# A change to a kernel

A Trainium2 kernel in Tile. Each change is traced through the code before it is run; then its result is given, and at the end why.

## The inputs

From the reference program:

~~~python
D_MODEL = 1024
BATCH = 1
SEQ = 1024
DEPTH = 1
CHUNK = 64
N_META = 16
META_PAD = CHUNK - N_META
A_HEADS = 6
A_DK = 64
A_DV = 64
A_WIDTH = A_HEADS * A_DV
B_HEADS = 6
B_HEADDIM = 64
B_WIDTH = B_HEADS * B_HEADDIM
B_GROUPS = 2
B_DSTATE = 128
B_CONV = 4
B_CONV_DIM = B_WIDTH + 2 * B_GROUPS * B_DSTATE
C_GROUPS = 16
C_GROUP_CH = 16
C_WIDTH = C_GROUPS * C_GROUP_CH
C_STATE = 64
D_MIX = A_WIDTH + B_WIDTH + C_WIDTH
D_FF = 4 * D_MODEL
SPLITS = (A_WIDTH, A_WIDTH, A_WIDTH, A_WIDTH, B_WIDTH, B_CONV_DIM, B_HEADS, C_WIDTH)
D_IN = sum(SPLITS)
ALPHA = (2 * DEPTH) ** 0.25
BETA = (8 * DEPTH) ** -0.25
LN_EPS = 1e-5
RMS_EPS = 1e-6
S5_MAX_RE = -1e-4
kernel_name = 'hybrid_hgrn2_ssd_s5_deepnorm'
_first_inputs = setup_inputs
_narrow_inputs = setup_inputs
~~~

The reference program's inputs, by name, type and shape:

~~~text
x: float32 [1, 1024, 1024]
meta_tokens: float32 [16, 1024]
w_in: float32 [1, 1024, 3078]
hgrn_lb_logits: float32 [1, 384]
hgrn_norm_w: float32 [1, 64]
m2_conv_w: float32 [1, 4, 896]
m2_conv_b: float32 [1, 896]
m2_dt_bias: float32 [1, 6]
m2_a_log: float32 [1, 6]
m2_d: float32 [1, 6]
m2_norm_w: float32 [1, 384]
s5_a_re: float32 [1, 16, 64]
s5_a_im: float32 [1, 16, 64]
s5_log_dt: float32 [1, 16]
s5_b_re: float32 [1, 16, 64, 16]
s5_b_im: float32 [1, 16, 64, 16]
s5_c_re: float32 [1, 16, 16, 64]
s5_c_im: float32 [1, 16, 16, 64]
s5_d: float32 [1, 256]
s5_glu_w: float32 [1, 256, 256]
s5_glu_b: float32 [1, 256]
w_out: float32 [1, 1024, 1024]
ln1_g: float32 [1, 1024]
ln1_b: float32 [1, 1024]
w_mlp_in: float32 [1, 1024, 4096]
w_mlp_out: float32 [1, 4096, 1024]
ln2_g: float32 [1, 1024]
ln2_b: float32 [1, 1024]
~~~

## The kernel

This version passes the check below. Parts that the changes do not touch are left out, as marked.

~~~python
from contextlib import ExitStack
import concourse.bass as bass
import concourse.tile as tile
from concourse import mybir
from concourse._compat import with_exitstack
F32 = mybir.dt.float32
F32R = mybir.dt.float32r
I32 = mybir.dt.int32
AF = mybir.ActivationFunctionType
ALU = mybir.AluOpType
AX = mybir.AxisListType
PSUM = bass.MemoryType.PSUM
DRAM = bass.MemoryType.DRAM
D = 1024
SEQ = 1024
META = 16
T = SEQ + META
KD = D // 128
DFF = 4096
# ... lines 20 to 23 left out
NCH = SEQ // 128
SL = 8
SJ = T // SL
# ... lines 27 to 43 left out
    for _ in range(3):
# ... lines 45 to 52 left out
def tile_trunk(ctx, tc, xT, x_tok, w_vdt, w_ch, w_out, w_mi, w_mo, glu_w, pack, kconst,
               ln_gb, out, dbg=None):
    nc = tc.nc
    V, S, G, PE = nc.vector, nc.scalar, nc.gpsimd, nc.tensor
    dbg = dbg or {}
    def dump(name, ap):
        if name in dbg:
            nc.sync.dma_start(out=dbg[name], in_=ap)
    def tt(e, out, a, b, op):
        e.tensor_tensor(out=out, in0=a, in1=b, op=op)
    def mul(e, out, a, b):
        e.tensor_tensor(out=out, in0=a, in1=b, op=ALU.mult)
    def add(e, out, a, b):
        e.tensor_tensor(out=out, in0=a, in1=b, op=ALU.add)
# ... lines 67 to 69 left out
        V.scalar_tensor_tensor(out=out, in0=a, scalar=s, in1=b, op0=op0, op1=op1)
# ... lines 71 to 75 left out
    def split(hi, lo, src, ehi="act"):
        if ehi == "act":
            S.copy(hi, src)
        else:
            V.tensor_copy(hi, src)
        sub(V, lo, src, hi.bitcast(F32))
    def mm3(out, wh, wl, xh, xl, start, stop):
        PE.matmul(out, wh, xh, start=start, stop=False)
        PE.matmul(out, wh, xl, start=False, stop=False)
        PE.matmul(out, wl, xh, start=False, stop=stop)
    const = ctx.enter_context(tc.tile_pool(name="const", bufs=1))
    small = ctx.enter_context(tc.tile_pool(name="small", bufs=2))
    dram = ctx.enter_context(tc.tile_pool(name="dram", bufs=1, space=DRAM))
    pk = const.tile([128, NPACK], F32, name="pk")
    kc = const.tile([128, 834], F32, name="kc")
    def pc(name, *dims):
        o, w = POFF[name]
        a = pk[:, o:o + w]
        if dims:
            a = a.rearrange("p (a b) -> p a b", a=dims[0])
        return a
    ident = kc[:, 0:128]
    tri_le = kc[:, 128:256]
# ... lines 99 to 103 left out
    def rsqrt(out, x, n):
# ... lines 105 to 108 left out
        ts(V, i.bitcast(I32), x.bitcast(I32), 1, op0=ALU.logical_shift_right)
        ts(V, out.bitcast(I32), i.bitcast(I32), -1.0, float(0x5F3759DF), ALU.mult, ALU.add)
        ts(V, h, x, -0.5)
        for _ in range(3):
# ... lines 113 to 115 left out
    def load_h(src):
        raw = wpool.tile([128, 512], F32, tag="raw", name="raw", bufs=4)
        nc.sync.dma_start(out=raw, in_=src)
        hi = wpool.tile([128, 512], F32R, tag="hi", name="hi")
        lo = wpool.tile([128, 512], F32R, tag="lo", name="lo")
        split(hi, lo, raw)
        return hi, lo
    def load_w(src):
        return [load_h(src[:, 512 * j:512 * j + 512]) for j in range(2)]
    def kslices(w):
        return [[p.rearrange("p (k m) -> p k m", k=4)[:, k] for p in h] for h in w for k in range(4)]
    wctx = ExitStack()
    wpool = wctx.enter_context(tc.tile_pool(name="w", bufs=4))
    xs_ctx = ExitStack()
    xpool = xs_ctx.enter_context(tc.tile_pool(name="x", bufs=1))
    xh = xpool.tile([128, KD, T], F32R, name="xh")
# ... lines 132 to 146 stand in the diff
    wvl = wv.tile([128, KD, 390], F32R, name="wvl")
    ps0 = st0.enter_context(tc.tile_pool(name="ps0", bufs=8, space=PSUM))
    pv = {t: ps0.tile([128, 512], F32, tag="pv", name="pv") for t in range(1, 9)}
    for k in range(KD):
        wr = wv.tile([128, 390], F32, tag="wvr", name="wvr", bufs=2)
        nc.sync.dma_start(out=wr, in_=w_vdt[:, k, :])
        xr = wv.tile([128, T], F32, tag="xr", name="xr", bufs=2)
# ... lines 154 to 157 left out
        split(wvh[:, k], wvl[:, k], wr)
        split(xh[:, k], xl[:, k], xr)
        for t in range(1, 9):
            c0, n = tok(t)
            mm3(pv[t][:, 0:390], xh[:, k, c0:c0 + n], xl[:, k, c0:c0 + n],
                wvh[:, k], wvl[:, k], k == 0, k == KD - 1)
    for t in range(1, 9):
        S.copy(vt[t], pv[t][:, 0:384])
        V.tensor_copy(mb_small[:, t, :], pv[t][:, 384:390])
    p0 = ps0.tile([128, 512], F32, tag="pv", name="pv")
    for k in range(KD):
        mm3(p0[0:META, 0:390], xh[:, k, 0:META], xl[:, k, 0:META], wvh[:, k], wvl[:, k],
            k == 0, k == KD - 1)
# ... lines 171 to 176 stand in the diff
        return psG.tile([128, 512], F32, tag="g", name="pg")
    def pm(tag, bufs):
        return psM.tile([128, 512], F32, tag=tag, name="pm_" + tag, bufs=bufs)
# ... lines 180 to 185 left out
    def gemm_ch(j, blocks, evac):
        w = kslices(load_w(w_ch[j]))
        for c0, n in blocks:
            ps = pg()
            for k in range(KD):
                mm3(ps[:, :n], w[k][0], w[k][1], xh[:, k, c0:c0 + n], xl[:, k, c0:c0 + n],
                    k == 0, k == KD - 1)
            evac(ps[:, :n], c0, n)
    u_d = dram.tile([2, 128, SL, SJ], F32, name="u_d")
    y_d = dram.tile([2, 128, SL, SJ], F32, name="y_d")
    mixA_d = dram.tile([128, 3, SEQ], F32, name="mixA_d")
    mixC_d = dram.tile([128, 2, SEQ], F32, name="mixC_d")
    def exp_small(out, x):
        k = spool.tile([128, 8], F32, name="ex_k", tag="ex_k")
        r = spool.tile([128, 8], F32, name="ex_r", tag="ex_r")
# ... lines 201 to 208 left out
        ts(V, out, out, 1.0, op0=ALU.add)
# ... lines 210 to 212 left out
    def s5_params():
        n8 = lambda nm: spool.tile([128, 8], F32, name=nm)
        are, aim, ldt = pc("are"), pc("aim"), pc("ldt")
        lre, dt, xr, ang = n8("lre"), n8("s5dt"), n8("xr5"), n8("ang")
        mag, th, om, em1 = n8("mag"), n8("th5"), n8("om5"), n8("em1")
        kq, r, s2, sn, cm1, cs = n8("kq"), n8("r5"), n8("s2"), n8("sn"), n8("cm1"), n8("cs")
        lr, li, nr, den, sre, sim, t0 = n8("lr"), n8("li"), n8("nr"), n8("den"), n8("sre"), n8("sim"), n8("t05")
        ts(V, lre, are, S5_MAX_RE, op0=ALU.min)
# ... lines 221 to 224 left out
        S.activation(out=th, in_=xr, func=AF.Tanh, scale=0.5)
# ... lines 226 to 235 left out
        S.activation(out=s2, in_=r, func=AF.Sin, scale=0.5)
        S.activation(out=sn, in_=r, func=AF.Sin)
        stt(cm1, s2, -2.0, s2, ALU.mult, ALU.mult)
        ts(V, cs, cm1, 1.0, op0=ALU.add)
# ... lines 240 to 270 left out
    def bc(a, shape, axes):
        for ax in axes:
            a = a.unsqueeze(ax)
        return a.to_broadcast(shape)
    S5T = {}
    def s5_small():
        cs, sn, mag, lr, li, sre, sim = s5_params()
        tmp = [spool.tile([128, 128], F32, name=f"cts{i}") for i in range(2)]
        sh = [128, 8, 16]
# ... lines 280 to 306 left out
    def s5_tables(ct):
        i4 = slice(4 * ct, 4 * ct + 4)
        tg = [spool.tile([128, 576], F32, tag=f"ctg{i}", name=f"ctg{i}") for i in range(2)]
        er = spool.tile([128, 4, SJ + 1], F32, tag="er", name="er")
        ei = spool.tile([128, 4, SJ + 1], F32, tag="ei", name="ei")
# ... lines 312 to 316 left out
        while m < SJ:
            n = min(m, SJ - m)
            shp = [128, 4, n]
            cmul(V, er[:, :, m + 1:m + n + 1], ei[:, :, m + 1:m + n + 1], er[:, :, 1:n + 1], ei[:, :, 1:n + 1],
                 er[:, :, m:m + 1].to_broadcast(shp), ei[:, :, m:m + 1].to_broadcast(shp), [4, n], tg)
# ... lines 322 to 324 left out
        wt = spool.tile([128, 2, 4, 8, 16], F32, tag="bufA", name="wt")
        cmul(V, wt[:, 0], wt[:, 1], bc(S5T["bbr"][:, i4], sh4, [2]), bc(S5T["bbi"][:, i4], sh4, [2]),
             bc(pwr[:, :, 0:8], sh4, [3]), bc(pwi[:, :, 0:8], sh4, [3]), [4, 8, 16], tg)
        sh5 = [128, 4, 9, 16]
        cpr = spool.tile(sh5, F32, tag="cpr", name="cpr")
        cpn = spool.tile(sh5, F32, tag="cpn", name="cpn")
        cre, cim, ncr = pc("cre", 8)[:, i4], pc("cim", 8)[:, i4], S5T["ncr"][:, i4]
        cmul(V, cpr, None, bc(cre, sh5, [2]), bc(cim, sh5, [2]), bc(pwr, sh5, [3]), bc(pwi, sh5, [3]), [4, 9, 16], tg)
        cmul(V, cpn, None, bc(ncr, sh5, [2]), bc(cim, sh5, [2]), bc(pwi, sh5, [3]), bc(pwr, sh5, [3]), [4, 9, 16], tg)
        return dict(er=er, ei=ei, cpr=cpr, cpn=cpn, wt=wt)
    def s5_weights(ct, K):
        wt, cpr, cpn = K["wt"], K["cpr"], K["cpn"]
        W = spool.tile([128, 4, 2, 128], F32, tag="W5", name="W5")
        for i2 in range(2):
            ps = p_tr()
            for a in range(2):
                for ri in range(2):
                    o = (a * 2 + ri) * 128
                    PE.transpose(ps[:, o:o + 128], wt[:, ri, 2 * i2 + a].rearrange("p s c -> p (s c)"), ident)
            S.copy(W[:, 2 * i2:2 * i2 + 2].rearrange("p a r n -> p (a r n)"), ps)
        Tz = spool.tile([128, 8, 128], F32, tag="Tz", name="Tz")
        for g2 in range(2):
            KS = spool.tile([16, 4, 240], F32, tag="bufC", name="KS")
            V.memset(KS[:, :, 0:112], 0.0)
            ps = p_o()
            q0 = 64 * g2
            for i in range(4):
                for n, (l, r) in enumerate(((S5T["bbr"], cpr), (S5T["bbi"], cpn))):
                    PE.matmul(ps[0:16, i * 128:(i + 1) * 128], l[q0:q0 + 64, 4 * ct + i, :],
                              r[q0:q0 + 64, i, 0:8, :].rearrange("p s c -> p (s c)"),
# ... lines 355 to 369 stand in the diff
        ta = spool.tile([128, 2, 4, SJ], F32, tag="bufA", name="ta5")
        tb = spool.tile([128, 2, 4, SJ], F32, tag="bufC", name="tb5")
        for i in range(4):
            ps = p_sc()
            for ri in range(2):
                for g2 in range(2):
                    PE.matmul(ps[64 * g2:64 * g2 + 64, ri * SJ:(ri + 1) * SJ],
                              W[:, i, ri, 64 * g2:64 * g2 + 64], U[:, 2 * i + g2, :],
                              start=True, stop=True, skip_group_check=True)
            v = ps[:, 0:2 * SJ].rearrange("p (r j) -> p r j", r=2)
            sh = [128, 2, SJ]
            mul(V, ta[:, :, i], v, bc(er[:, i, 1:SJ + 1], sh, [1]))
            mul(V, tb[:, :, i], v, bc(ei[:, i, 1:SJ + 1], sh, [1]))
# ... lines 383 to 385 left out
        for ri in range(2):
            for i in range(4):
                V.tensor_tensor_scan(out=z[:, ri, i], data0=S5T["rho"][:, 4 * ct + i:4 * ct + i + 1].to_broadcast([128, SJ]),
# ... lines 389 to 392 left out
        tg = [spool.tile([128, 576], F32, tag=f"ctg{i}", name=f"ctg{i}") for i in range(2)]
        cmul(V, X[:, 0, :, 1:SJ], X[:, 1, :, 1:SJ], z[:, 0, :, 0:n], z[:, 1, :, 0:n],
             er[:, :, 1:SJ], ei[:, :, 1:SJ], [4, n], tg)
        Y = spool.tile([128, 8, SJ], F32, tag="bufC", name="Y5")
        for gs in ((0, 2, 4), (1, 3, 5), (6,), (7,)):
            ps = p_o()
            for a, g in enumerate(gs):
                i, q0 = g // 2, 64 * (g % 2)
                o = ps[:, a * SJ:(a + 1) * SJ]
                PE.matmul(o, K["Tz"][:, g, :], U[:, g, :], start=True, stop=False, skip_group_check=True)
                for ri, nm in enumerate(("cpr", "cpn")):
                    PE.matmul(o, K[nm][q0:q0 + 64, i, 1:9, :].rearrange("p s c -> p (s c)"),
                              X[q0:q0 + 64, ri, i, :], start=False, stop=(ri == 1), skip_group_check=True)
# ... lines 406 to 416 stand in the diff
        ts(V, p, p, 0.044715, 1.0, ALU.mult, ALU.add)
        mul(V, p, p, y)
        S.activation(out=p, in_=p, func=AF.Tanh, scale=GELU_C)
        stt(y, p, 1.0, y, ALU.add, ALU.mult)
# ... lines 421 to 427 stand in the diff
                ps = p_o()
                js = slice(2 + 64 * tb, 2 + 64 * tb + 64)
                pv_ = ps.rearrange("p (t j) -> p t j", t=SL)
                for ci in range(2):
                    PE.matmul(pv_, gw[:, ci, 128 * co:128 * co + 128], g2[ci][:, :, js],
                              start=(ci == 0), stop=(ci == 1))
                sg = sp2.tile([128, 512], F32, tag="glus", name="glus")
# ... lines 435 to 441 stand in the diff
            S.copy(dst[:, c0:c0 + n], ps)
        return f
    def ev_u(uch):
        def f(ps, c0, n):
# ... lines 446 to 452 stand in the diff
    for ct in range(2):
        uch = sp2.tile([128, SL, SJ], F32, tag="uch", name="uch")
        gemm_ch(ct, TB3, ev_u(uch))
        if ct == 0:
            s5_weights(0, K5)
            U = s5_in(0, uch)
            y0 = lambda: s5_half(0, K5, U)
    gemm_ch(2, TB3, ev_to(zf[:, 0]))
    g2 = [y0()]
    gemm_ch(3, TB3, ev_to(zf[:, 1]))
    K5 = s5_tables(1)
    s5_weights(1, K5)
    U = s5_in(1, uch)
    gemm_ch(4, TB3, ev_to(zf[:, 2]))
    g2.append(s5_half(1, K5, U))
    for ct in range(3):
        gemm_ch(5 + ct, TB2, ev_to(qr[:, ct]))
    s5_glu(g2)
# ... lines 471 to 477 stand in the diff
        lbl = pc("lbl")
        mx = const.tile([128, 3], F32, name="lbmx")
        ex = const.tile([128, 3], F32, name="lbex")
# ... lines 481 to 483 left out
        S.activation(out=ex, in_=ex, func=AF.Exp)
# ... lines 485 to 489 left out
    St = hw.tile([128, 3, 64], F32, name="St")
    HB = []
    for i in range(2):
        hb = dict(A=hw.tile([128, 3, 2, 128], F32, name=f"A{i}"), B=hw.tile([128, 3, 128], F32, name=f"B{i}"),
                  QK=hw.tile([128, 3, 128], F32, name=f"QK{i}"), P=hw.tile([128, 6, 128], F32, name=f"P{i}"),
                  F={h: hw.tile([128, 3, 128 // h], F32, name=f"F{h}_{i}") for h in (1, 2, 4, 8, 16, 32, 64, 128)})
        G.memset(hb["A"][0:64, :, 1, :], 0.0)
        G.memset(hb["A"][64:128, :, 0, :], 0.0)
        G.memset(hb["P"], 0.0)
        HB.append(hb)
    hms = slice(0, 64), slice(64, 128)
    def hg_gates(hb, c0, n):
        z = zf[:, :, c0:c0 + n]
        s1 = hw.tile([128, 3, 128], F32, tag="sg1", name="sg1", bufs=2)
        s2 = hw.tile([128, 3, 128], F32, tag="sg2", name="sg2", bufs=2)
        S.activation(out=s1[:, :, :n], in_=z, func=AF.Sigmoid)
        S.activation(out=s2[:, :, :n], in_=z, func=AF.Sigmoid, scale=-1.0)
        for ct in range(3):
            stt(hb["F"][1][:, ct, :n], s2[:, ct, :n], lb[:, ct:ct + 1], s1[:, ct, :n], ALU.mult, ALU.add)
            ts(G, hb["B"][:, ct, :n], s2[:, ct, :n], oml[:, ct:ct + 1], 0.0, ALU.mult, ALU.add)
    def hg_decay(hb, h, n, with_a):
# ... lines 511 to 513 left out
        if with_a:
            for hh, e in ((1, G), (0, V)):
                Av = hb["A"][hms[hh], :, hh, :n].rearrange("p c (b two l) -> p c b two l", two=2, l=h)[:, :, :, 1, :]
                mul(e, Av, Av, F[hms[hh], :, :, 0:1].to_broadcast([64, 3, nb, h]))
        mul(V, Bv[:, :, :, 0, :], Bv[:, :, :, 0, :], F[:, :, :, 1:2].to_broadcast([128, 3, nb, h]))
        mul(V, hb["F"][2 * h][:, :, :nb], F[:, :, :, 0], F[:, :, :, 1])
    def hg_keys(hb, n):
        ps = p_tr()
        for ct in range(3):
            PE.transpose(ps[0:n, ct * 128:ct * 128 + 128], hb["B"][:, ct, 0:n], ident)
# ... lines 524 to 527 left out
        ps = p_tr()
        for ct in range(3):
# ... lines 530 to 540 left out
        ps = hg_state_mm(kd, vt[0], META)
        V.tensor_copy(St, ps)
    def hg_prep(c):
# ... lines 544 to 546 left out
        q = qr[:, :, c0:c0 + 128]
        sq = hw.tile([128, 3, 128], F32, tag="sq1", name="sq1")
        S.activation(out=sq, in_=q, func=AF.Sigmoid)
        mul(G, sq, sq, q)
        for hh in range(2):
            mul(V, hb["A"][hms[hh], :, hh, :], sq[hms[hh]], hb["F"][1][hms[hh]])
        mul(G, hb["QK"], sq, hb["B"])
    def hg_level(c, h):
        hb = HB[c % 2]
        nbc = 64 // h
        ps = p_sc()
        for ct in range(3):
            Av = hb["A"][:, ct].rearrange("p g (b two l) -> p g b two l", two=2, l=h)[:, :, :, 1, :]
            PE.matmul(ps[:, ct * 128:ct * 128 + 128].rearrange("p (g b l) -> p g b l", g=2, l=h),
# ... lines 561 to 563 left out
        if h >= 32:
            for b in range(nbc):
                rows = slice(2 * h * b, 2 * h * b + h)
                S.copy(dst[rows, :, b], src[rows, :, b])
        else:
            lv = h.bit_length() - 1
            m = km[:, lv * 64:lv * 64 + 64].unsqueeze(1).to_broadcast([128, 6, 64])
            V.copy_predicated(dst, m.rearrange("p h (b l) -> p h b l", l=h), src)
        hg_decay(hb, h, 128, True)
    def hg_out(c):
# ... lines 574 to 576 left out
        for ct in range(3):
            PE.matmul(po[:, 384 + 2 * ct:386 + 2 * ct], hb["QK"][:, ct], ind2, start=(ct == 0), stop=False,
                      skip_group_check=True)
        for h in range(6):
            o = po[:, h * 64:h * 64 + 64]
            PE.matmul(o, hb["P"][:, h, :], v[:, h * 64:h * 64 + 64], start=False, stop=False, skip_group_check=True)
            PE.matmul(o, hb["A"][:, h // 2, h % 2, :], St[:, h // 2, :], start=False, stop=(h == 5),
                      skip_group_check=True)
        kd = hg_keys(hb, 128)
        ps = hg_state_mm(kd, v, 128)
        for ct in range(3):
            stt(St[:, ct], St[:, ct], hb["F"][128][:, ct, 0:1], ps[:, ct], ALU.mult, ALU.add)
        dg = small.tile([128, 6], F32, tag="dg", name="dg")
        S.copy(dg, po[:, 384:390])
        o = hw.tile([128, 6, 64], F32, tag="o", name="o", bufs=2)
        mul(G, o, v.rearrange("p (h v) -> p h v", h=6), bc(dg, [128, 6, 64], [2]))
# ... lines 593 to 599 stand in the diff
        ms = small.tile([128, 6], F32, tag="ms", name="ms")
        rs = small.tile([128, 6], F32, tag="rs", name="rs")
        V.tensor_reduce(out=ms, in_=sq, axis=AX.X, op=ALU.add)
        ts(V, ms, ms, 1.0 / 64, RMS_EPS, ALU.mult, ALU.add)
        rsqrt(rs, ms, 6)
        mul(V, o, o, bc(rs, [128, 6, 64], [2]))
        pt = p_tr()
        of = o.rearrange("p h v -> p (h v)")
        for ct in range(3):
            PE.transpose(pt[:, ct * 128:ct * 128 + 128], of[:, ct * 128:ct * 128 + 128], ident)
        mul(V, sgc, pt[:, 0:384].rearrange("p (c t) -> p c t", c=3), sgc)
        nc.sync.dma_start(out=mixA_d[:, :, c * 128:c * 128 + 128], in_=sgc)
        dump(f"mixA{c}", sgc)
    sg_d = dram.tile([128, 3, SEQ], F32, name="sg_d")
    sz_d = dram.tile([128, 3, SEQ], F32, name="sz_d")
    xb_d = dram.tile([128, 7, T], F32, name="xb_d")
    hnw = pc("hnw")
    def ev_silu(dst, w):
        def f(ps, c0, n):
            sg = stg.tile([128, 512], F32, tag="sig", name="sig")
            S.activation(out=sg[:, :n], in_=ps, func=AF.Sigmoid)
            stt(sg[:, :n], sg[:, :n], w, ps, ALU.mult, ALU.mult)
            nc.sync.dma_start(out=dst[:, c0 - META:c0 - META + n], in_=sg[:, :n])
        return f
    convw, convb = pc("convw", 7), pc("convb")
    def proj_xbc(ct):
        raw = stg.tile([128, T + 3], F32, tag="craw", name="craw", bufs=1)
        V.memset(raw[:, 0:3], 0.0)
        gemm_ch(14 + ct, TB3, ev_to(raw[:, 3:T + 3]))
        cv = stg.tile([128, T], F32, tag="cv", name="cv", bufs=1)
        S.activation(out=cv, in_=raw[:, 0:T], func=AF.Identity, scale=convw[:, ct, 0:1], bias=convb[:, ct:ct + 1])
        for w in range(1, 4):
            stt(cv, raw[:, w:w + T], convw[:, ct, w:w + 1], cv, ALU.mult, ALU.add)
        sg = raw[:, 0:T]
        S.activation(out=sg, in_=cv, func=AF.Sigmoid)
        mul(G, cv, cv, sg)
# ... lines 636 to 639 left out
    def hg_unit(c, j):
# ... lines 641 to 646 left out
        else:
            hg_norm(c, outs.pop(c))
    for st in range(LAG * (NCH - 1) + 10):
        units.append([(lambda c=c, j=st - LAG * c: hg_unit(c, j)) for c in range(NCH) if 0 <= st - LAG * c < 10])
    tiles = [lambda ct=ct: gemm_ch(8 + ct, TB2, ev_silu(sg_d[:, ct], hnw)) for ct in range(3)]
# ... lines 652 to 654 left out
    for j, tl in enumerate(tiles):
        tl()
        want = len(units) * (j + 1) // len(tiles)
        while done < want:
            for f in units[done]:
                f()
            done += 1
    wk.close()
    hg.close()
# ... lines 664 to 673 stand in the diff
        x, e, s, w, q, dA = f48("mx"), f48("me"), f48("msx"), f48("mw"), f48("mq"), f48("dA")
        sh = [128, 9, 6]
        add(V, x.rearrange("p (c h) -> p c h", c=9), mb_small, bc(pc("dtb"), sh, [1]))
        S.activation(out=e, in_=x, func=AF.Abs)
        S.activation(out=e, in_=e, func=AF.Exp, scale=-1.0)
        ts(V, q, e, 2.0, op0=ALU.add)
        V.reciprocal(q, q)
        mul(V, s, e, q)
        mul(V, w, s, s)
        ts(V, q, w, 1.0 / 15)
        for c in (13, 11, 9, 7, 5, 3):
            stt(q, q, 1.0 / c, w, ALU.add, ALU.mult)
        stt(q, q, 1.0, s, ALU.add, ALU.mult)
        ts(V, q, q, 2.0)
        stt(x, x, 0.0, q, ALU.max, ALU.add)
        ae = const.tile([128, 6], F32, name="ae")
        S.activation(out=ae, in_=pc("alog"), func=AF.Exp)
        ts(V, ae, ae, -1.0)
        mul(V, dA.rearrange("p (c h) -> p c h", c=9), x.rearrange("p (c h) -> p c h", c=9), bc(ae, sh, [1]))
        ps = p_o()
        ea, ds, el = f48("ea"), f48("ds"), f48("el")
        for j, (l, o) in enumerate(((tri_le, ea), (tri_gt, ds), (ones_m, el))):
            PE.matmul(ps[:, 64 * j:64 * j + 48], l, dA[:, 6:54], start=(j == 0), stop=False, skip_group_check=True)
        PE.matmul(ps[0:META, 256:262], tri_gt[0:META, 0:META], dA[0:META, 0:6], start=False, stop=True,
                  skip_group_check=True)
        for j, o in enumerate((ea, ds, el)):
            S.activation(out=o[:, 6:54], in_=ps[:, 64 * j:64 * j + 48], func=AF.Exp)
        S.activation(out=ds[0:META, 0:6], in_=ps[0:META, 256:262], func=AF.Exp)
        dh = const.tile([128, 54], F32R, name="dAh")
        dl = const.tile([128, 54], F32, name="dAl")
        V.tensor_copy(dh, dA)
        sub(V, dl, dA, dh.bitcast(F32))
        gth = const.tile([128, 128], F32R, name="gth")
        V.tensor_copy(gth, tri_gt)
        m54.update(dt=x, ea=ea, ds=ds, el=el, dh=dh, dl=dl, gth=gth)
# ... lines 709 to 715 stand in the diff
        for j in range(2):
            PE.transpose(p2[0:n, j * 128:j * 128 + 128], xb[:, 3 + j, 0:n], ident)
        xs = mb.tile([128, 6, 64], F32, tag="xs", name="xs", bufs=2)
        S.copy(xs[0:n].rearrange("p h v -> p (h v)"), p1[0:n, 0:384])
        bt = mb.tile([128, 256], F32, tag="bt", name="bt")
        S.copy(bt[0:n], p2[0:n, 0:256])
        sh = [n, 6, 64]
        xd = mb.tile([128, 6, 64], F32, tag="xd", name="xd", bufs=2)
        xe = mb.tile([128, 6, 64], F32, tag="xe", name="xe")
        mul(V, xd[0:n], xs[0:n], bc(col("dt", c)[0:n], sh, [2]))
        mul(G, xe[0:n], xd[0:n], bc(col("ds", c)[0:n], sh, [2]))
        return xs, xd, xe, bt
    def mb_state_mm(bt, xe, n):
        ps = p_sc()
        for g in range(2):
            PE.matmul(ps[:, g * 192:g * 192 + 192], bt[0:n, g * 128:g * 128 + 128],
                      xe[0:n, 3 * g:3 * g + 3].rearrange("p h v -> p (h v)"),
                      start=(g == 0), stop=(g == 1), skip_group_check=True)
        return ps[:, 0:384].rearrange("p (h v) -> p h v", h=6)
# ... lines 735 to 761 stand in the diff
                      skip_group_check=True)
        sc = mb.tile([128, 2, 128], F32, tag="scm", name="scm")
# ... lines 764 to 770 stand in the diff
                      skip_group_check=True)
        for g in range(2):
            PE.matmul(pf[:, g * 192:g * 192 + 192], xb[:, 5 + g, :],
                      S2[:, 3 * g:3 * g + 3].rearrange("p h v -> p (h v)"), start=(g == 0), stop=(g == 1),
# ... lines 775 to 791 stand in the diff
        rs = small.tile([128, 2], F32, tag="rsm", name="rsm")
        for g in range(2):
            S.activation(out=sq[:, g * 192:g * 192 + 192], in_=yf[:, g * 192:g * 192 + 192], func=AF.Square,
                         accum_out=ms[:, g:g + 1])
        ts(V, ms, ms, 1.0 / 192, RMS_EPS, ALU.mult, ALU.add)
        rsqrt(rs, ms, 2)
        mnw = pc("mnw")
# ... lines 799 to 827 stand in the diff
            ps = pg()
            for k in range(n):
                mm3(ps, h[:, k], l[:, k], w[k][half][0], w[k][half][1], k == 0, k == n - 1)
            if first:
# ... lines 832 to 853 stand in the diff
        mv = small.tile([128, 2], F32, tag="mv", name="mv")
        V.bn_aggr(out=mv, in_=st.rearrange("p a b -> p (a b)"))
        ve = small.tile([128, 1], F32, tag="lve", name="lve")
        rs = small.tile([128, 1], F32, tag="lrs", name="lrs")
        nm = small.tile([128, 1], F32, tag="lnm", name="lnm")
        ts(V, ve, mv[:, 1:2], LN_EPS, op0=ALU.add)
# ... lines 860 to 867 stand in the diff
            ps = p_sc()
            for j in range(4):
                k = 4 * q + j
                PE.transpose(ps[:, j * 128:j * 128 + 128], acc[t][:, k * 128:k * 128 + 128], ident)
# ... lines 872 to 938 stand in the diff
    c = np.ascontiguousarray
    x = f["x"][0]
    w = f["w_in"][0]
    o = np.cumsum([0, 384, 384, 384, 384, 384, 896, 6, 256])
    q, fr, i, g, z, xbc, dt, u = [w[:, o[j]:o[j + 1]] for j in range(8)]
    xT = c(np.concatenate([f["meta_tokens"], x], axis=0).T)
    w_vdt = c(np.concatenate([i, dt], axis=1).reshape(KD, 128, 390).transpose(1, 0, 2))
    cols = np.concatenate([u, fr, q, g, z, xbc], axis=1)
    nt = cols.shape[1] // 128
    w_ch = c(cols.reshape(KD, 128, nt, 128).transpose(2, 1, 0, 3).reshape(nt, 128, 1024))
    w_out = c(f["w_out"][0].reshape(8, 128, D))
    w_mi = c(f["w_mlp_in"][0].reshape(KD, 128, 32, 128).transpose(2, 1, 0, 3).reshape(32, 128, 1024))
    w_mo = c(f["w_mlp_out"][0].reshape(32, 128, D))
    glu = c(f["s5_glu_w"][0].reshape(2, 128, 256).transpose(1, 0, 2))
    def rows(a):
# ... lines 954 to 956 left out
    p = {
        "convw": f["m2_conv_w"][0].reshape(4, 7, 128).transpose(2, 1, 0).reshape(128, 28),
        "convb": f["m2_conv_b"][0].reshape(7, 128).T,
        "lbl": f["hgrn_lb_logits"][0].reshape(3, 128).T,
        "hnw": np.concatenate([f["hgrn_norm_w"][0]] * 2).reshape(128, 1),
        "s5d": f["s5_d"][0].reshape(2, 128).T,
        "glub": f["s5_glu_b"][0].reshape(2, 128).T,
# ... lines 964 to 967 left out
        "dtb": rows(f["m2_dt_bias"][0]), "alog": rows(f["m2_a_log"][0]), "md": rows(f["m2_d"][0]),
        "mnw": rows(f["m2_norm_w"][0]),
    }
    pack = c(np.concatenate([p[n].reshape(128, wd) for n, wd in _PACK], axis=1))
# ... lines 972 to 984 left out
    ln_gb = c(np.stack([f["ln1_g"][0], f["ln1_b"][0], f["ln2_g"][0], f["ln2_b"][0]]))
    return dict(xT=xT, x_tok=c(x), w_vdt=w_vdt, w_ch=w_ch, w_out=w_out, w_mi=w_mi, w_mo=w_mo, glu_w=glu,
                pack=pack, kconst=kconst, ln_gb=ln_gb)
# ... lines 988 to 999 left out
~~~

## The check

Each version is built for the chip and then run in the instruction-level simulator with its race detector on. The run must end, and the outputs must be finite and agree with the reference within bounds. A version can fail by a data race, a semaphore race, a deadlock, NaN or inf, wrong values, a read of memory that it has not written, or a refusal by the build. The simulator fills memory that was never written with NaN and refuses most reads of bytes that still belong to an earlier tile. Tile gives a tile its slot at its first write; tiles of one tag take their slots in the order in which the code first writes them, while other ready work may be reordered; a deadlock over slots is found when the kernel is built. The race detector takes semaphore waits and drains, with what follows from them, as order. Queue order serves between TensorE's matmuls and transposes, except in the row-tile case below; on another engine it does not order a compute instruction's write after an earlier compute instruction's read, whatever the distance. It also counts as data races, when nothing orders them, two engines on one PSUM bank and 32-partition quadrant, reads included; two matmuls from different row tiles of one tiling mode into one bank and quadrant; and two Pool instructions in which different Q7 cores both read or both write the same 16 partitions, the cores being counted from each operand's start partition. A wait on an engine's compute instruction covers its earlier compute instructions. Most reads of SBUF or PSUM bytes last written under another tensor's name are refused, padding included.

## Change 1, to the kernel above

~~~diff
--- before.py
+++ after.py
@@ -132,15 +132,13 @@
     xl = xpool.tile([128, KD, T], F32R, name="xl")
     hg = ExitStack()
     hpool = hg.enter_context(tc.tile_pool(name="hg", bufs=1, side="right", reuse_waits="tile"))
-    zf = hpool.tile([128, 3, T], F32, name="zf")
-    qr = hpool.tile([128, 3, T], F32, name="qr")
     vt = [hpool.tile([128, 384], F32, name=f"v{t}") for t in range(NCH + 1)]
     mb_small = const.tile([128, 9, 6], F32, name="dtraw")
     G.memset(mb_small, 0.0)
     def tok(t):
         return (0, META) if t == 0 else (META + 128 * (t - 1), 128)
     s5 = ExitStack()
-    spool = s5.enter_context(tc.tile_pool(name="s5", bufs=1, side="right"))
+    spool = s5.enter_context(tc.tile_pool(name="s5", bufs=1))
     st0 = ExitStack()
     wv = st0.enter_context(tc.tile_pool(name="wv", bufs=1, side="right"))
     wvh = wv.tile([128, KD, 390], F32R, name="wvh")
@@ -171,6 +169,10 @@
     S.copy(vt[0][0:META], p0[0:META, 0:384])
     V.tensor_copy(mb_small[0:META, 0, :], p0[0:META, 384:390])
     st0.close()
+    zq = hg.enter_context(tc.tile_pool(name="zq", bufs=1, side="right", reuse_waits="tile"))
+    zf = zq.tile([128, 3, T], F32, name="zf")
+    qr = zq.tile([128, 3, T], F32, name="qr")
+    stg = hg.enter_context(tc.tile_pool(name="stg", bufs=2, side="right", reuse_waits="tile"))
     psG = ctx.enter_context(tc.tile_pool(name="psG", bufs=3, space=PSUM, reuse_waits="tile"))
     psM = ctx.enter_context(tc.tile_pool(name="psM", bufs=1, space=PSUM, reuse_waits="tile"))
     def pg():
@@ -355,15 +357,15 @@
                               start=(n == 0), stop=(n == 1), skip_group_check=True)
             S.copy(KS[:, :, 112:240], ps[0:16, :].rearrange("p (a n) -> p a n", a=4))
             for s in range(8):
-                nc.gpsimd.dma_start(out=Tz.rearrange("p (i g) n -> p i g n", g=2)[16 * s:16 * s + 16, :, g2],
+                nc.sync.dma_start(out=Tz.rearrange("p (i g) n -> p i g n", g=2)[16 * s:16 * s + 16, :, g2],
                                     in_=KS[:, :, 16 * s:16 * s + 128])
         K.update(W=W, Tz=Tz)
     def s5_in(ct, uch):
         U = sp2.tile([128, 8, SJ], F32, tag="U5", name="U5")
-        nc.gpsimd.dma_start(out=u_d[ct], in_=uch)
+        nc.sync.dma_start(out=u_d[ct], in_=uch)
         uv = u_d[ct].rearrange("(g c) s j -> s c g j", c=16)
         for s in range(8):
-            nc.gpsimd.dma_start(out=U[16 * s:16 * s + 16], in_=uv[7 - s])
+            nc.sync.dma_start(out=U[16 * s:16 * s + 16], in_=uv[7 - s])
         return U
     def s5_half(ct, K, U):
         W, er, ei = K["W"], K["er"], K["ei"]
@@ -406,11 +408,11 @@
             S.copy(Y[:, gs[0]:gs[-1] + 1:2], ps[:, 0:len(gs) * SJ].rearrange("p (g j) -> p g j", j=SJ))
         yv = y_d[ct].rearrange("(g c) t j -> t c g j", c=16)
         for t in range(8):
-            nc.gpsimd.dma_start(out=yv[t], in_=Y[16 * t:16 * t + 16])
+            nc.sync.dma_start(out=yv[t], in_=Y[16 * t:16 * t + 16])
         y = sp2.tile([128, T], F32, name=f"g2{ct}")
-        p = spool.tile([128, T], F32, tag="bufA", name="gp")
-        nc.gpsimd.dma_start(out=y, in_=y_d[ct].rearrange("p t j -> p (t j)"))
-        nc.gpsimd.dma_start(out=p, in_=u_d[ct].rearrange("p t j -> p (t j)"))
+        p = sp2.tile([128, T], F32, tag="uch", name="gp")
+        nc.sync.dma_start(out=y, in_=y_d[ct].rearrange("p t j -> p (t j)"))
+        nc.sync.dma_start(out=p, in_=u_d[ct].rearrange("p t j -> p (t j)"))
         dump(f"s5y{ct}", y)
         stt(y, p, pc("s5d")[:, ct:ct + 1], y, ALU.mult, ALU.add)
         mul(V, p, y, y)
@@ -421,7 +423,7 @@
         return y.rearrange("p (t j) -> p t j", t=SL)
     def s5_glu(g2):
         gw = sp2.tile([128, 2, 256], F32, name="gw")
-        nc.gpsimd.dma_start(out=gw, in_=glu_w)
+        nc.sync.dma_start(out=gw, in_=glu_w)
         for co in range(2):
             mc = spool.tile([128, SEQ], F32, tag="bufC", name="mc")
             for tb in range(2):
@@ -435,7 +437,7 @@
                 S.activation(out=sg, in_=ps, func=AF.Sigmoid, bias=pc("glub")[:, co:co + 1], scale=0.5)
                 dst = mc[:, 512 * tb:512 * tb + 512].rearrange("p (j t) -> p t j", t=SL)
                 stt(dst, g2[co][:, :, js], 0.5, sg.rearrange("p (t j) -> p t j", t=SL), ALU.mult, ALU.mult)
-            nc.gpsimd.dma_start(out=mixC_d[:, co], in_=mc)
+            nc.sync.dma_start(out=mixC_d[:, co], in_=mc)
             dump(f"mixC{co}", mc)
     def ev_to(dst):
         def f(ps, c0, n):
@@ -446,7 +448,7 @@
             j0, nj = c0 // SL, n // SL
             S.copy(uch[:, :, j0:j0 + nj], ps.rearrange("p (j s) -> p s j", s=SL))
         return f
-    sp2 = s5.enter_context(tc.tile_pool(name="s5b", bufs=1, side="right", reuse_waits="tile"))
+    sp2 = s5.enter_context(tc.tile_pool(name="s5b", bufs=1, reuse_waits="tile"))
     s5_small()
     K5 = s5_tables(0)
     Us = []
@@ -471,7 +473,6 @@
     s5.close()
     wk = ExitStack()
     hw = wk.enter_context(tc.tile_pool(name="hw", bufs=1, side="right", reuse_waits="tile"))
-    stg = wk.enter_context(tc.tile_pool(name="stg", bufs=2, side="right", reuse_waits="tile"))
     lb = const.tile([128, 3], F32, name="lb")
     oml = const.tile([128, 3], F32, name="oml")
     def hg_bounds():
@@ -593,7 +594,7 @@
         add(V, o, o, po[:, 0:384].rearrange("p (h v) -> p h v", h=6))
         return o
     def hg_norm(c, o):
-        sgc = stg.tile([128, 3, 128], F32, tag="sgc", name="sgc")
+        sgc = hw.tile([128, 3, 128], F32, tag="sgc", name="sgc", bufs=2)
         nc.sync.dma_start(out=sgc, in_=sg_d[:, :, c * 128:c * 128 + 128])
         sq = hw.tile([128, 6, 64], F32, tag="sq", name="sq")
         S.activation(out=sq, in_=o, func=AF.Square)
@@ -664,10 +665,16 @@
     xs_ctx.close()
     wctx.close()
     wpool = ctx.enter_context(tc.tile_pool(name="w2", bufs=8, reuse_waits="tile"))
-    mbx = ExitStack()
     accp = ctx.enter_context(tc.tile_pool(name="acc", bufs=1, reuse_waits="tile"))
     acc = [accp.tile([128, D], F32, name=f"acc{t}") for t in range(NCH)]
+    gb = accp.tile([128, 2, D], F32, name="gb")
+    rp = ctx.enter_context(tc.tile_pool(name="rp", bufs=2, reuse_waits="tile"))
+    ffp = ctx.enter_context(tc.tile_pool(name="ff", bufs=8, reuse_waits="tile"))
+    mbx = ExitStack()
     mb = mbx.enter_context(tc.tile_pool(name="mb", bufs=1, reuse_waits="tile"))
+    h1p = ctx.enter_context(tc.tile_pool(name="h1a", bufs=1, side="right", reuse_waits="tile"))
+    h1 = [[h1p.tile([128, KD, 512], F32R, name=f"h1_0_{j}") for j in range(2)], None]
+    mixB_d = dram.tile([128, 3, SEQ], F32, name="mixB_d")
     f48 = lambda nm: const.tile([128, 54], F32, name=nm)
     m54 = {}
     def mb_dt():
@@ -709,7 +716,7 @@
     S2 = mb.tile([128, 6, 64], F32, name="S2")
     def col(nm, c):
         return m54[nm][:, 6 * c:6 * c + 6]
-    def mb_keys(xb, c, n, keep):
+    def mb_keys(xb, c, n):
         p1, p2 = p_tr(), p_o()
         for j in range(3):
             PE.transpose(p1[0:n, j * 128:j * 128 + 128], xb[:, j, 0:n], ident)
@@ -735,27 +742,31 @@
     def mb_meta():
         xb = mb.tile([128, 7, 128], F32, tag="xb", name="xb", bufs=2)
         nc.sync.dma_start(out=xb[:, 0:5, 0:META], in_=xb_d[:, 0:5, 0:META])
-        _, _, xe, bt = mb_keys(xb, 0, META, False)
+        _, _, xe, bt = mb_keys(xb, 0, META)
         V.tensor_copy(S2, mb_state_mm(bt, xe, META))
-    mp = ExitStack()
-    def mb_chunk(c):
+    MS = {}
+    def mb_load(c):
         c0 = META + 128 * c
         xb = mb.tile([128, 7, 128], F32, tag="xb", name="xb", bufs=2)
         nc.sync.dma_start(out=xb, in_=xb_d[:, :, c0:c0 + 128])
         sz = mb.tile([128, 3, 128], F32, tag="sz", name="sz", bufs=2)
         nc.sync.dma_start(out=sz, in_=sz_d[:, :, 128 * c:128 * c + 128])
+        MS[c] = dict(xb=xb, sz=sz)
+    def mb_scores(c):
+        m = MS[c]
+        xb = m["xb"]
         L = mb.tile([128, 6, 128], F32, tag="L", name="L")
-        rh = mb.tile([128, 6, 128], F32R, tag="rh", name="rh")
-        rl = mb.tile([128, 6, 128], F32R, tag="rl", name="rl")
-        sh = [128, 6, 128]
-        mul(G, rh, bc(tri_le, sh, [1]), bc(col("dh", c + 1).bitcast(F32), sh, [2]))
-        mul(G, rl, bc(tri_le, sh, [1]), bc(col("dl", c + 1), sh, [2]))
         for g in range(2):
+            rh = mb.tile([128, 3, 128], F32R, tag="rh", name="rh")
+            rl = mb.tile([128, 3, 128], F32R, tag="rl", name="rl")
+            sh, hs = [128, 3, 128], slice(3 * g, 3 * g + 3)
+            mul(G, rh, bc(tri_le, sh, [1]), bc(col("dh", c + 1).bitcast(F32)[:, hs], sh, [2]))
+            mul(G, rl, bc(tri_le, sh, [1]), bc(col("dl", c + 1)[:, hs], sh, [2]))
             ps = p_sc()
             o = ps[:, 0:384].rearrange("p (h t) -> p h t", h=3)
-            PE.matmul(o, m54["gth"], rh[:, 3 * g:3 * g + 3], start=True, stop=False)
-            PE.matmul(o, m54["gth"], rl[:, 3 * g:3 * g + 3], start=False, stop=True)
-            S.activation(out=L[:, 3 * g:3 * g + 3], in_=o, func=AF.Exp)
+            PE.matmul(o, m54["gth"], rh, start=True, stop=False)
+            PE.matmul(o, m54["gth"], rl, start=False, stop=True)
+            S.activation(out=L[:, hs], in_=o, func=AF.Exp)
         ps = p_sc()
         for g in range(2):
             PE.matmul(ps[:, g * 128:g * 128 + 128], xb[:, 3 + g, :], xb[:, 5 + g, :], start=(g == 0), stop=(g == 1),
@@ -764,7 +775,12 @@
         mul(V, sc, ps[:, 0:256].rearrange("p (g t) -> p g t", g=2), bc(tri_le, [128, 2, 128], [1]))
         L4 = L.rearrange("p (g h) t -> p g h t", g=2)
         mul(V, L4, L4, bc(sc, [128, 2, 3, 128], [2]))
-        xs, xd, xe, bt = mb_keys(xb, c + 1, 128, True)
+        m["L"] = L
+        m["keys"] = mb_keys(xb, c + 1, 128)
+    def mb_out(c):
+        m = MS[c]
+        xb, L = m["xb"], m["L"]
+        xs, xd, xe, bt = m["keys"]
         py, pf = p_o(), p_tr()
         for h in range(6):
             PE.matmul(py[:, h * 64:h * 64 + 64], L[:, h, :], xd[:, h, :], start=(h == 0), stop=(h == 5),
@@ -775,17 +791,20 @@
                       skip_group_check=True)
         sh6 = [128, 6, 64]
         y = mb.tile(sh6, F32, tag="y", name="y", bufs=2)
+        mul(G, xs, xs, bc(pc("md"), sh6, [2]))
         mul(V, y, pf[:, 0:384].rearrange("p (h v) -> p h v", h=6), bc(col("ea", c + 1), sh6, [2]))
-        mul(G, xs, xs, bc(pc("md"), sh6, [2]))
         add(V, y, y, py[:, 0:384].rearrange("p (h v) -> p h v", h=6))
         add(G, y, y, xs)
         ps = mb_state_mm(bt, xe, 128)
         mul(V, S2, S2, bc(col("el", c + 1), sh6, [2]))
         add(V, S2, S2, ps)
+        m["y"] = y
+    def mb_norm(c):
+        m = MS[c]
+        sz, yf = m["sz"], m["y"].rearrange("p h v -> p (h v)")
         pz = p_tr()
         for j in range(3):
             PE.transpose(pz[:, j * 128:j * 128 + 128], sz[:, j], ident)
-        yf = y.rearrange("p h v -> p (h v)")
         mul(V, yf, yf, pz[:, 0:384])
         sq = mb.tile([128, 384], F32, tag="sqm", name="sqm")
         ms = small.tile([128, 2], F32, tag="msm", name="msm")
@@ -799,29 +818,27 @@
         for g in range(2):
             gs = slice(g * 192, g * 192 + 192)
             stt(yf[:, gs], yf[:, gs], rs[:, g:g + 1], mnw[:, gs], ALU.mult, ALU.mult)
+    def mb_final(c, keep):
+        yf = MS.pop(c)["y"].rearrange("p h v -> p (h v)")
         pt = p_tr()
         for j in range(3):
             PE.transpose(pt[:, j * 128:j * 128 + 128], yf[:, j * 128:j * 128 + 128], ident)
-        mh = mb.tile([128, 3, 128], F32R, tag="mh", name="mh", bufs=2)
-        ml = mb.tile([128, 3, 128], F32R, tag="ml", name="ml", bufs=2)
-        split(mh.rearrange("p c t -> p (c t)"), ml.rearrange("p c t -> p (c t)"), pt[:, 0:384])
-        if f"mixB{c}" in dbg:
-            tmpd = mb.tile([128, 384], F32, tag="dbgm", name="dbgm")
-            V.tensor_copy(tmpd, pt[:, 0:384])
-            dump(f"mixB{c}", tmpd)
-        return mh, ml
-    mb_dt()
-    for n_ in ("dt", "ea", "ds", "el"):
-        dump("m_" + n_, m54[n_])
-    mb_meta()
+        if keep:
+            mh = mb.tile([128, 3, 128], F32R, tag="mh", name="mh", bufs=2)
+            ml = mb.tile([128, 3, 128], F32R, tag="ml", name="ml", bufs=2)
+            split(mh.rearrange("p c t -> p (c t)"), ml.rearrange("p c t -> p (c t)"), pt[:, 0:384])
+            return mh, ml
+        S.copy(yf, pt[:, 0:384])
+        nc.sync.dma_start(out=mixB_d[:, :, 128 * c:128 * c + 128], in_=yf.rearrange("p (c t) -> p c t", c=3))
     def part_split(src_d, n, t):
         src = mb.tile([128, 3, 128], F32, tag="pf", name="pf", bufs=2)
         nc.sync.dma_start(out=src[:, 0:n], in_=src_d[:, :, t * 128:t * 128 + 128])
-        h = mb.tile([128, 3, 128], F32R, tag="ph", name="ph", bufs=2)
-        l = mb.tile([128, 3, 128], F32R, tag="pl", name="pl", bufs=2)
+        h = mb.tile([128, 3, 128], F32R, tag="mh", name="ph", bufs=2)
+        l = mb.tile([128, 3, 128], F32R, tag="ml", name="pl", bufs=2)
         split(h[:, 0:n], l[:, 0:n], src[:, 0:n])
         return h, l
-    def part_mm(w, h, l, t, first):
+    def part_mm(w, hl, t, first):
+        h, l = hl
         n = len(w)
         for half in range(2):
             cs = slice(512 * half, 512 * half + 512)
@@ -832,22 +849,7 @@
                 stt(acc[t][:, cs], acc[t][:, cs], ALPHA, ps, ALU.mult, ALU.add)
             else:
                 add(V, acc[t][:, cs], acc[t][:, cs], ps)
-    for t in range(NCH):
-        nc.sync.dma_start(out=acc[t], in_=x_tok[t * 128:(t + 1) * 128, :])
-    wc = [load_w(w_out[6 + k]) for k in range(2)]
-    for t in range(NCH):
-        h, l = part_split(mixC_d, 2, t)
-        part_mm(wc, h, l, t, True)
-    wa = [load_w(w_out[k]) for k in range(3)]
-    for t in range(NCH):
-        h, l = part_split(mixA_d, 3, t)
-        part_mm(wa, h, l, t, False)
-    h1p = ctx.enter_context(tc.tile_pool(name="h1", bufs=1, side="right", reuse_waits="tile"))
-    h1 = [[h1p.tile([128, KD, 512], F32R, name=f"h1_{half}_{j}") for j in range(2)] for half in range(2)]
-    gb = mb.tile([128, 2, D], F32, name="gb1")
-    for j in range(2):
-        nc.sync.dma_start(out=gb[:, j], in_=ln_gb[j:j + 1, :].to_broadcast([128, D]))
-    def layer_norm(x, gbt, tmp_pool):
+    def layer_norm(x, e):
         st = small.tile([128, 2, 6], F32, tag="bst", name="bst")
         for j in range(2):
             V.bn_stats(out=st[:, j], in_=x[:, 512 * j:512 * j + 512])
@@ -860,8 +862,11 @@
         rsqrt(rs, ve, 1)
         stt(nm, mv[:, 0:1], -1.0, rs, ALU.mult, ALU.mult)
         S.activation(out=x, in_=x, func=AF.Identity, scale=rs, bias=nm)
-        mul(V, x, x, gbt[:, 0])
-        add(V, x, x, gbt[:, 1])
+        mul(e, x, x, gb[:, 0])
+        add(e, x, x, gb[:, 1])
+    def load_gb(j0):
+        for j in range(2):
+            nc.sync.dma_start(out=gb[:, j], in_=ln_gb[j0 + j:j0 + j + 1, :].to_broadcast([128, D]))
     def h1_transpose(t):
         half, tt_ = t // 4, t % 4
         for q in range(2):
@@ -872,67 +877,130 @@
             pv4 = ps.rearrange("p (k t) -> p k t", k=4)
             cs = slice(tt_ * 128, tt_ * 128 + 128)
             split(h1[half][0][:, 4 * q:4 * q + 4, cs], h1[half][1][:, 4 * q:4 * q + 4, cs], pv4)
-    wb = [load_w(w_out[3 + k]) for k in range(3)]
-    for t in range(NCH):
-        h, l = mb_chunk(t)
-        part_mm(wb, h, l, t, False)
-        layer_norm(acc[t], gb, mb)
-        dump(f"h1_{t}", acc[t])
-        h1_transpose(t)
-    mbx.close()
     NF = 4
-    ffp = ctx.enter_context(tc.tile_pool(name="ff", bufs=6, reuse_waits="tile"))
-    rp = ctx.enter_context(tc.tile_pool(name="rp", bufs=2, reuse_waits="tile"))
-    def mlp_up(f):
-        w = kslices(load_w(w_mi[f]))
-        fh = ffp.tile([128, SEQ], F32R, tag="fh", name="fh")
-        fl = ffp.tile([128, SEQ], F32R, tag="fl", name="fl")
-        return w, fh, fl
-    def mlp_up_half(u, half):
-        w, fh, fl = u
+    NP = DFF // 128 // NF
+    seen = set()
+    def ff_tiles():
+        return (ffp.tile([128, 512], F32R, tag="fh", name="fh"), ffp.tile([128, 512], F32R, tag="fl", name="fl"))
+    def up(w, fhl, half):
         ps = pg()
         for k in range(KD):
             mm3(ps, w[k][0], w[k][1], h1[half][0][:, k], h1[half][1][:, k], k == 0, k == KD - 1)
         r = rp.tile([128, 512], F32, tag="r", name="r")
         S.activation(out=r, in_=ps, func=AF.Relu)
         mul(V, r, r, r)
-        cs = slice(512 * half, 512 * half + 512)
-        split(fh[:, cs], fl[:, cs], r)
-    gb2 = rp.tile([128, 2, D], F32, name="gb2", bufs=1)
-    for j in range(2):
-        nc.sync.dma_start(out=gb2[:, j], in_=ln_gb[2 + j:3 + j, :].to_broadcast([128, D]))
-    def down(p, ups, t, half, wd):
-        cs = slice(512 * half, 512 * half + 512)
-        tk = slice(t * 128, t * 128 + 128)
+        split(fhl[0], fhl[1], r)
+    def down(fs, wd, t, dh):
+        cs = slice(512 * dh, 512 * dh + 512)
+        tk = slice((t % 4) * 128, (t % 4) * 128 + 128)
         ps = pg()
         for j in range(NF):
-            _, fh, fl = ups[j]
-            mm3(ps, fh[:, tk], fl[:, tk], wd[j][0], wd[j][1], j == 0, j == NF - 1)
-        if p == 0:
+            mm3(ps, fs[j][0][:, tk], fs[j][1][:, tk], wd[j][0], wd[j][1], j == 0, j == NF - 1)
+        if (t, dh) in seen:
+            add(V, acc[t][:, cs], acc[t][:, cs], ps)
+        else:
+            seen.add((t, dh))
             stt(acc[t][:, cs], acc[t][:, cs], ALPHA, ps, ALU.mult, ALU.add)
+    def up_units(p, halves, fs):
+        us = []
+        ws = {}
+        def one(j, half):
+            if j not in ws:
+                ws[j] = kslices(load_w(w_mi[p * NF + j]))
+            fs[half][j] = ff_tiles()
+            up(ws[j], fs[half][j], half)
+        for j0 in range(0, NF, 2):
+            for half in halves:
+                for j in (j0, j0 + 1):
+                    us.append(lambda j=j, half=half: one(j, half))
+        return us
+    def down_units(p, halves, fs, last=()):
+        us = []
+        wd = {}
+        def one(t, dh):
+            if dh not in wd:
+                wd[dh] = [load_h(w_mo[p * NF + j][:, 512 * dh:512 * dh + 512]) for j in range(NF)]
+            down([fs[t // 4][j] for j in range(NF)], wd[dh], t, dh)
+        def end(t):
+            layer_norm(acc[t], V if t % 2 else G)
+            nc.sync.dma_start(out=out[t * 128:(t + 1) * 128, :], in_=acc[t])
+        ts_ = [t for h in halves for t in range(4 * h, 4 * h + 4)]
+        if last and len(halves) == 1:
+            for t in ts_:
+                us += [lambda t=t: one(t, 0), lambda t=t: one(t, 1), lambda t=t: end(t)]
         else:
-            add(V, acc[t][:, cs], acc[t][:, cs], ps)
-    npc = DFF // 128 // NF
-    for p in range(npc):
-        ups = []
-        if p == 0:
-            for j in range(2):
-                ups.append(mlp_up(j))
-            for half in range(2):
-                for u in ups:
-                    mlp_up_half(u, half)
-        for j in range(len(ups), NF):
-            u = mlp_up(p * NF + j)
-            ups.append(u)
-            for half in range(2):
-                mlp_up_half(u, half)
-        for half in range(2):
-            wd = [load_h(w_mo[p * NF + j][:, 512 * half:512 * half + 512]) for j in range(NF)]
-            for t in range(NCH):
-                down(p, ups, t, half, wd)
-                if p == npc - 1 and half == 1:
-                    layer_norm(acc[t], gb2, rp)
-                    nc.sync.dma_start(out=out[t * 128:(t + 1) * 128, :], in_=acc[t])
+            for dh in range(2):
+                for t in ts_:
+                    us.append(lambda t=t, dh=dh: one(t, dh))
+                    if dh == 1 and t // 4 in last:
+                        us.append(lambda t=t: end(t))
+        return us
+    def piece(p, halves, last=()):
+        fs = {h: [None] * NF for h in halves}
+        return up_units(p, halves, fs) + down_units(p, halves, fs, last)
+    def run(*streams):
+        n = max(len(x) for x in streams)
+        pos = [0] * len(streams)
+        for i in range(1, n + 1):
+            for j, x in enumerate(streams):
+                while pos[j] < len(x) * i // n:
+                    x[pos[j]]()
+                    pos[j] += 1
+    for t in range(NCH):
+        nc.sync.dma_start(out=acc[t], in_=x_tok[t * 128:(t + 1) * 128, :])
+    load_gb(0)
+    mb_dt()
+    for n_ in ("dt", "ea", "ds", "el"):
+        dump("m_" + n_, m54[n_])
+    def part_units(src_d, rows, ts_, first):
+        us = []
+        w = []
+        def one(t):
+            if not w:
+                w.extend(load_w(w_out[r]) for r in rows)
+            part_mm(w, part_split(src_d, len(rows), t), t, first)
+        return [lambda t=t: one(t) for t in ts_]
+    def mamba(c):
+        return [lambda: mb_load(c), lambda: mb_scores(c), lambda: mb_out(c), lambda: mb_norm(c)]
+    h0, h1_ = range(0, 4), range(4, 8)
+    pend = {}
+    mba = [mb_meta] + sum([mamba(c) for c in h0], [])
+    run(part_units(mixC_d, (6, 7), range(NCH), True) + part_units(mixA_d, (0, 1, 2), range(NCH), False), mba)
+    wb = []
+    def partB(t):
+        if not wb:
+            wb.extend(load_w(w_out[3 + k]) for k in range(3))
+        part_mm(wb, mb_final(t, True), t, False)
+    for t in h0:
+        partB(t)
+        layer_norm(acc[t], G)
+        dump(f"h1_{t}", acc[t])
+    for t in h0:
+        h1_transpose(t)
+    mbb = sum([mamba(c) + [lambda c=c: mb_final(c, False)] for c in h1_], [])
+    run(piece(0, [0]) + piece(1, [0]), mbb)
+    for f in part_units(mixB_d, (3, 4, 5), h1_, False):
+        f()
+    for t in h1_:
+        layer_norm(acc[t], G)
+        dump(f"h1_{t}", acc[t])
+    mbx.close()
+    h1q = ctx.enter_context(tc.tile_pool(name="h1b", bufs=1, reuse_waits="tile"))
+    h1[1] = [h1q.tile([128, KD, 512], F32R, name=f"h1_1_{j}") for j in range(2)]
+    fs2 = {h: [None] * NF for h in range(2)}
+    u2 = up_units(2, [0, 1], fs2)
+    u2[0]()
+    u2[1]()
+    for t in h1_:
+        h1_transpose(t)
+    load_gb(2)
+    for f in u2[2:] + down_units(2, [0, 1], fs2):
+        f()
+    for p in range(3, NP):
+        for f in piece(p, [0, 1], last=(0,) if p == NP - 1 else ()):
+            f()
+    for f in piece(0, [1]) + piece(1, [1], last=(1,)):
+        f()
 def _layout(inputs):
     import numpy as np
     f = {k: np.asarray(v) for k, v in inputs.items()}
~~~

### Trace

1. Hunks in order.
   - zf and qr move from `hg` to a later pool `zq`; `spool` moves to the left side.
   - `stg` opens early, under `hg`.
   - The S5 DMAs go from `nc.gpsimd` to `nc.sync`; `gp` moves from tag `bufA` to `sp2` tag `uch`.
   - `sp2` moves left; `sgc` moves to `hw` with bufs=2.
   - New pools `rp`, `ff` (bufs=8), `h1a`; `gb` sits in `accp`; DRAM tile `mixB_d` is added.
   - `mb_keys` loses an argument; `mb_chunk` becomes `mb_load`, `mb_scores`, `mb_out`, `mb_norm`, `mb_final`; rh/rl are halved and rotate per group.
   - `ph`/`pl` share tags `mh`/`ml`; `layer_norm` takes an engine.
   - The MLP becomes unit lists merged by `run`.

2. Pool lifetimes. `zq` opens after `st0.close()`, and zf/qr are first written by `ev_to` in `gemm_ch(2...)` and `gemm_ch(5+ct...)`, which come later. `spool` opens on the left after `xpool`, and `s5.close()` precedes `xs_ctx.close()`, so the nesting holds. `stg` now coexists with S5, adding sig 2×2048, craw 4172 and cv 4160, which is 12428 bytes per partition. Several S5 tiles and NPACK lie in omitted lines, so that total cannot be formed and gives no finding.

3. DMA engines. All moved transfers are plain F32 copies; the Trainium skill allows those on the SP queue and reserves casts and accumulates, which these are not, for GpSimd. Does the read of `u_d` follow its write? Both use the same DRAM tile, so Tile records the dependency. Closed.

4. `gp` under tag `uch`. uch(0) is last read by `s5_in(0)`, uch(1) by `s5_in(1)`. Order of first writes: uch0, uch1, gp0, gp1. gp0 is written in `y0()`, after `gemm_ch(2)`, while `s5_in(1, uch)` comes later. Does gp0 wait for uch1's release, and does that release wait for gp0? uch1's reader is `nc.sync.dma_start(out=u_d[ct], in_=uch)`, which needs only uch1 and u_d. It can be issued ahead of gp0. The U5 tile is not needed for it. No cycle appears.

5. Half-size rh/rl: group 0 writes [128,3,128] and two matmuls read it; group 1's first write waits for them. Each out is 384 columns, 1536 bytes, within one bank. G reads SBUF only. Closed.

6. The weight tags. `wpool` has 8 hi and 8 lo. An up pair holds two `load_w`, that is 4 hi; `wd[0]` and `wd[1]` hold 4 each, 8 in all, in the interleaved last piece. wa and wb hold 6. Within 8, with later loads written after earlier uses. Closed by the counts.

7. ff slots. piece(0,[0]) uses 4 fh, piece(1,[0]) 4, fs2 uses 8; each group's downs come before the following group's reuse. `u2[0]` and `u2[1]` are half 0, j 0 and 1, so h1[1] is first read in `u2[2]`, after `h1_transpose` for tokens 4..7. `seen` makes the ALPHA scaling happen once per (t, dh). `load_gb(2)` follows every first-norm reader. The arithmetic is complete: half 0 gets pieces 0..7, half 1 gets 2..7 then 0 and 1.

8. The Mamba tiles that outlive a unit. `mamba(c)` is load, scores, out, norm. For c=0..3, `mba` runs all four with no `mb_final`; `partB(t)` calls `mb_final(t, True)` only after `run(...)` returns. The y tile is `y = mb.tile(sh6, F32, tag="y", name="y", bufs=2)`, and `mb_final` reads it: `yf = MS.pop(c)["y"]`, then `PE.transpose(pt..., yf...)`.
   - Chunk 0: y0 takes slot 0 at `mul(V, y, pf...)`.
   - Chunk 1: y1 takes slot 1.
   - Chunk 2: y2's first write needs y0 released. A release depends on all accessors, and y0's last accessor is the transpose in `mb_final(0)`, written after chunk 3's norm.

9. Can that transpose be moved ahead of y2's write? Its output `pt = p_tr()` belongs to a PSUM tag whose tiles are first written in code order. After chunk 1, the p_tr tiles before it include p1(2), pf(2), pz(2), p1(3), pf(3), pz(3). pf(2) is read by `mul(V, y, pf...)`, which waits for y2's slot. pz(2) is read by `mul(V, yf, yf, pz...)` on y2, so it is held too. pf(3) and pz(3) likewise wait for y3. pt would therefore need a fifth p_tr bank beside four held ones. The Trainium skill gives 8 banks per partition; psG takes 3, leaving 5 for psM, where p_sc and p_o need at least one each. At most 3 can serve p_tr. The cycle is y2 → release of y0 → pt(0) → p_tr slot → reader of pf(2) → y2.

10. Does the second half repeat it? `mbb` appends `mb_final(c, False)` directly after each chunk, so at most two y tiles live there. The other per-chunk tiles in the first half also close: sz is last read in `mb_norm`, xs and xd in `mb_out`, both before their third allocation. Only y spans the four chunks.

11. Other new accesses. `layer_norm` with G multiplies SBUF acc by SBUF gb, which is legal. `S.copy(yf, pt[:, 0:384])` writes yf after the transposes have read it, ordered through pt. `mixB_d` is written for c=4..7 only and read for exactly h1_. None of these fails.

12. Weighing. The slot cycle on tag `y` does not depend on timing: four tiles must be live with two slots, and a PSUM tag bars the escape by reordering. It should be found while the kernel is built, before any value is computed. The unformable S5 space total is the only rival. The forecast is a deadlock over slots.

Verdict before the run: it deadlocks (chance of passing: 4 in 100).

### Result

The version deadlocked.

~~~text
DeadlockException: Deadlock detected!
Tile sz_5455 (needed by I-5456, InstDMACopy from kernel.py::753) is waiting for a slot of tag 'sz' (without tag= or offset=, a tile's tag is its name) of pool 'mb' (bufs=2); all of that tag's slots are held by sz_4667, sz_4869.
Tile y_4773 (needed by I-4775, InstTensorTensor from kernel.py::64) is waiting for a slot of tag 'y' (without tag= or offset=, a tile's tag is its name) of pool 'mb' (bufs=2); all of that tag's slots are held by y_4363, y_4541.
Tile xb_5717 (needed by I-5718, InstDMACopy from kernel.py::751) is waiting for a slot of tag 'xb' (without tag= or offset=, a tile's tag is its name) of pool 'mb' (bufs=2); all of that tag's slots are held by xb_4867, xb_5453.
Tile pm_tr_4811 (needed by I-4812, InstMatmult from kernel.py::807) is waiting for a slot of tag 'tr' of pool 'psM' (bufs=1); all of that tag's slots are held by pm_tr_4764.
Tile rh_5510 (needed by I-5512, InstTensorTensor from kernel.py::64) is waiting for a slot of tag 'rh' (without tag= or offset=, a tile's tag is its name) of pool 'mb' (bufs=1); all of that tag's slots are held by rh_5502.
Tile rl_5511 (needed by I-5513, InstTensorTensor from kernel.py::64) is waiting for a slot of tag 'rl' (without tag= or offset=, a tile's tag is its name) of pool 'mb' (bufs=1); all of that tag's slots are held by rl_5503.
Tile hi_5411 (needed by I-5413, InstTensorCopy from kernel.py::78) is waiting for a slot of tag 'hi' (without tag= or offset=, a tile's tag is its name) of pool 'w2' (bufs=8); all of that tag's slots are held by hi_5043, hi_5049, hi_5055, hi_5061, hi_5067, hi_5073, hi_5367, hi_5373.
Tile raw_5539 (needed by I-5540, InstDMACopy from kernel.py::118) is waiting for a slot of tag 'raw' (without tag= or offset=, a tile's tag is its name) of pool 'w2' (bufs=4); all of that tag's slots are held by raw_5409, raw_5415, raw_5457, raw_5463.
If the tiles on a line above must be live at the same time, raise bufs= for their tag or give some of them another tag.
[cut]
~~~

## Trying a fix

Step 8 found it: y_4773 is chunk 2's y, while y_4363 and y_4541, of chunks 0 and 1, hold both slots. pm_tr_4811, waiting on pm_tr_4764, is step 9's blocked PSUM escape. Four y tiles span the first `run`, so `bufs=4` supplies them and keeps the pipeline.

~~~diff
--- before.py
+++ after.py
@@ -791,5 +791,5 @@
                       skip_group_check=True)
         sh6 = [128, 6, 64]
-        y = mb.tile(sh6, F32, tag="y", name="y", bufs=2)
+        y = mb.tile(sh6, F32, tag="y", name="y", bufs=4)
         mul(G, xs, xs, bc(pc("md"), sh6, [2]))
         mul(V, y, pf[:, 0:384].rearrange("p (h v) -> p h v", h=6), bc(col("ea", c + 1), sh6, [2]))
~~~

Chunks 0 to 3 each get a y slot; the second half finishes each chunk before the next. The two extra slots cost 3072 bytes per partition. The printed pools w2, acc, rp, ff, mb and h1a come to 196096 bytes with them, leaving 16896 of 208 KiB for const and small, likely enough. The hi, raw, sz and xb waits look like consequences. A second fault hidden behind the deadlock remains possible. Chance of passing: 84 in 100.

The patched version passed the check.

The pass confirms that four `y` slots remove the deadlock and that the kernel then builds and runs; the patched version was not run on a chip. The patch cures the fault for the check, adds no order and keeps the whole change. It gives up 3072 bytes per partition. The forecast's "likely enough" guessed at left-out sizes in const; the build found room. One reading above needs correcting: the message places pm_tr_4811 at line 807, the transpose into `pz` in `mb_norm` of chunk 2. It is one of the tiles that step 9 counts before `pt`, not the `pt` of `mb_final` itself.

## Why change 1 failed

Tile gives a tile its slot at its first write and frees it only after its last accessor, so a tag needs as many slots as it has tiles that must live at once. Tiles of one tag are first written in code order. The slot at the first write and the code order come from the check's description. Before the change, `mb_chunk` transposed `y` within the same call, so two slots sufficed.

On a chip. The build stops while the instructions are being ordered, so no program exists and nothing reaches a chip.

The trace in hindsight. The forecast was right; steps 8, 9 and 10 decided it, and the slot cycle they describe holds. Step 1 calls `rp` and `ff` new pools: the diff shows both in the earlier version, and the change opens them sooner, `ff` with bufs=8 in place of 6 and half-width tiles. Step 9 rested on left-out lines for the `p_tr` slots and bounded them at 3; the message shows one, so a single held tile blocks the tag. Step 2 left the S5 space total open; the patched version passed the check, so space was no obstacle. That pass also shows no fault in the order of `uch` and `gp`, the weight slots or the `ff` slots in the check.

To carry over. When one loop body is split into units and a tile's last reader moves to a later phase, count the tiles first written before that reader runs against the tag's `bufs`. Then check whether the reader itself needs a slot of a tag already held by the blocked work.
